# A change to a kernel

A Trainium2 kernel in raw Bass. Each change is traced through the code before it is run; then its result is given, and at the end why.

## The inputs

From the reference program:

~~~python
D_MODEL = 2048
BATCH = 1
SEQ = 256
DEPTH = 1
SSM_WIDTH = D_MODEL // 2
SSM_GROUP = 16
SSM_GROUPS = SSM_WIDTH // SSM_GROUP
SSM_STATE = 64
ATTN_WIDTH = D_MODEL // 2
ATTN_HEADS = 8
ATTN_HEAD_DIM = ATTN_WIDTH // ATTN_HEADS // 2
ROPE_THETA = 10000.0
Q_BLOCK = 128
IN_WIDTH = SSM_WIDTH + 3 * ATTN_WIDTH + 2 * D_MODEL
N_GROUPS = 4
EXPERTS_PER_GROUP = 8
N_EXPERTS = N_GROUPS * EXPERTS_PER_GROUP
TOP_K = 2
D_FF_EXPERT = D_MODEL // 4
MOE_BLOCK = 128
NORM_EPS = 1e-6
SUBLN_EPS = 1e-5
kernel_name = "hybrid_s5_diffattn_hmoe_block"
~~~

The reference program's inputs, by name, type and shape:

~~~text
x: float32 [1, 256, 2048]
positions: int32 [1, 256]
norm1_w: float32 [1, 2048]
w_in: float32 [1, 2048, 8192]
ssm_lambda_re: float32 [1, 64, 64]
ssm_lambda_im: float32 [1, 64, 64]
ssm_log_dt: float32 [1, 64]
ssm_b_re: float32 [1, 64, 64, 16]
ssm_b_im: float32 [1, 64, 64, 16]
ssm_c_re: float32 [1, 64, 16, 64]
ssm_c_im: float32 [1, 64, 16, 64]
ssm_d: float32 [1, 1024]
ssm_glu_w: float32 [1, 1024, 1024]
ssm_glu_b: float32 [1, 1024]
attn_lambda_q1: float32 [1, 64]
attn_lambda_k1: float32 [1, 64]
attn_lambda_q2: float32 [1, 64]
attn_lambda_k2: float32 [1, 64]
attn_subln_w: float32 [1, 128]
w_proj_ssm: float32 [1, 1024, 2048]
w_proj_attn: float32 [1, 1024, 2048]
w_out: float32 [1, 2048, 2048]
norm2_w: float32 [1, 2048]
router_group_w: float32 [1, 2048, 4]
router_expert_w: float32 [1, 2048, 32]
expert_w_gate: float32 [1, 32, 2048, 512]
expert_w_up: float32 [1, 32, 2048, 512]
expert_w_down: float32 [1, 32, 512, 2048]
final_norm_w: float32 [2048]
~~~

## The kernel

This version passes the check below. Parts that the changes do not touch are left out, as marked.

~~~python
from contextlib import ExitStack
import concourse.bass as bass
from concourse import mybir
F32 = mybir.dt.float32
F32R = mybir.dt.float32r
I32 = mybir.dt.int32
U32 = mybir.dt.uint32
ALU = mybir.AluOpType
ACT = mybir.ActivationFunctionType
AX = mybir.AxisListType
P = 128
D = 2048
T = 256
TT = T // P
KT = D // P
W = 1024
WK = W // P
BLK = 512
CH = 8
CHF = CH * BLK
HK = CH // 2
# ... lines 22 to 27 stand in the diff
NJ = T // L
NQ = 4
QP = PR // NQ
H, HD = 8, 64
NG, EPG, NE = 4, 8, 32
# ... lines 33 to 48 left out
def bc(ap, axis, n):
    a = ap.unsqueeze(axis)
    s = list(a.shape)
    s[axis] = n
    return a.to_broadcast(s)
class Steps:
    def __init__(self, eng, sem):
        self.eng, self.sem, self.n = eng, sem, 0
    def __call__(self, ins):
        ins.then_inc(self.sem, 1)
        self.n += 1
        self.eng.wait_ge(self.sem, self.n)
def hybrid_block(nc, a, out, upto=99, dbg=None):
    ctx = ExitStack()
    with ctx:
# ... lines 64 to 68 left out
        def short(name, size):
            return nc.alloc_sbuf_tensor_at(name + "_r", [P, size], F32R, offset=place[name])
        def sem(name):
            return ctx.enter_context(nc.semaphore(name))
        ring = sb("ring", [P, DENSE_SLOTS * CHF])
        s3 = sb("s3", [P, CHF])
        r45 = sb("r45", [P, 2 * CHF])
        xa = sb("xa", [P, TT * D])
        ht = sb("ht", [P, KT * T])
# ... lines 78 to 80 left out
        sml = sb("sml", [P, 2048])
        par = sb("par", [P, 1056])
        bcw = sb("bcw", [P, 2048])
        rw = sb("rw", [P, KT * (NG + NE)])
        wp = sb("wp", [P, G * SM])
        ident = sb("ident", [P, P])
        mask = sb("mask", [P, 2 * P])
        ang = sb("ang", [P, 4 * 96])
# ... lines 89 to 94 stand in the diff
            t, c = (ring, c) if c < DENSE_SLOTS else (s3, 0) if c == 3 else (r45, c - 4)
            return t[:, c * CHF:(c + 1) * CHF]
        x_t = xa[:].rearrange("p (t d) -> p t d", t=TT)
        h_t = z[:, 0:TT * D].rearrange("p (t d) -> p t d", t=TT)
        hT = ht[:].rearrange("p (k t) -> p k t", k=KT)
        z_t = z[:].rearrange("p (t c) -> p t c", t=TT)
        bp = xa[:, 0:2048].rearrange("p (c q i m) -> p c q i m", c=2, q=QP, i=L)
        tq = xa[:, 2048:4096].rearrange("p (i x) -> p i x", i=L)
        up = xa[:, 2048:4096].rearrange("p (g i m) -> p g i m", g=16, i=L)
# ... lines 104 to 111 left out
        yp = ypk[:].rearrange("p (i x) -> p i x", i=L)
        st_j = st[:].rearrange("p (j c q) -> p j c q", c=2, q=PR)
        yg = st[:, 0:2048].rearrange("p (t c) -> p t c", t=TT)
# ... lines 115 to 136 left out
        qk = z_t[:, :, W:3 * W]
# ... lines 138 to 141 left out
        am = r45[:, 6144:6656]
        aT = r45[:, 6656:7168]
        sc8 = r45[:, 7168:7232]
        oa = xa[:, 0:2048].rearrange("p (t c) -> p t c", t=TT)
# ... lines 146 to 151 stand in the diff
        def pieces(base, rows):
            v = [z_r[:, 4096 * i + base:4096 * i + base + rows * T].rearrange("p (k t) -> p k t", k=rows) for i in range(2)]
            return [v[k // rows][:, k % rows] for k in range(2 * rows)], [v[n // (rows // 2)][:, 2 * (n % (rows // 2)):2 * (n % (rows // 2)) + 2]
                                                                         for n in range(rows)]
        yT_lo, yT_lo2 = pieces(0, 4)
        oT_lo, oT_lo2 = pieces(3 * W, 4)
        mT_lo, mT_lo2 = pieces(W, 8)
        def hi_slot(hc):
# ... lines 160 to 166 stand in the diff
        gu = z[:, 4096:5120].rearrange("p (c f) -> p c f", c=2)
        ys = z[:, 5120:7168].rearrange("p (n d) -> p n d", n=4)
        xg = z[:, 7168:7680]
        aTe = z[:, 7680:7808].rearrange("p (k s) -> p k s", k=FK)
# ... lines 171 to 178 left out
        cmp48 = bcw[0:1, 0:MAXI * NE].rearrange("p (i e) -> p i e", i=MAXI)
# ... lines 180 to 185 left out
        sela = ht[:, 1344:1408].rearrange("p (t s) -> p t s", t=TT)
        rem = ang[:, 0:4].rearrange("p (t k) -> p t k", t=TT)
        gw = ang[:, 4:8].rearrange("p (t k) -> p t k", t=TT)
        tabf = ang[0:1, 96:96 + 1 + MAXI]
# ... lines 190 to 206 stand in the diff
        PE_QK = 21
        PE_ROUND = 22
        LO_A0 = 2 + 4 + 4 * NQ + NQ + 8 + 2 * 6
        def blocks_of(wap, kt_total):
            return wap.rearrange("(p k) n -> p k n", k=kt_total)
        win = blocks_of(a["w_in"][0], KT)
# ... lines 213 to 215 left out
        wout = blocks_of(a["w_out"][0], KT)
        x_d = a["x"][0].rearrange("(t p) d -> p t d", p=P)
        out_d = out[0].rearrange("(t p) d -> p t d", p=P)
        def chunk3(c):
            return slot(c).rearrange("p (k n) -> p k n", k=CH)
        dense = []
        for n in range(2):
            dense.append(glu[:, :, n * BLK:(n + 1) * BLK])
        for n in range(4):
            dense.append(wps[:, :, n * BLK:(n + 1) * BLK])
            dense.append(wpa[:, :, n * BLK:(n + 1) * BLK])
        for n in range(4):
# ... lines 228 to 251 stand in the diff
            def expert_chunks(e):
                for name in ("expert_w_gate", "expert_w_up"):
                    w = a[name][0, e].rearrange("e (p k) n -> p (e k) n", k=KT)
                    for c in range(2):
                        yield w[:, c * CH:(c + 1) * CH, :], "k"
# ... lines 257 to 259 left out
            def fill(c, src, kind):
                s_ = EXP_SLOT[c]
                dst = chunk3(s_) if kind == "k" else slot(s_).rearrange("p (k n) -> p k n", k=2)
                sp.dma_start(dst, src).then_inc(full[s_], 16)
            for c, (src, kind) in enumerate(expert_chunks(bass.ds(0, 1))):
                if c == 0:
                    sp.wait_ge(S["mT_ps"], 1)
                elif c == 3:
                    sp.wait_ge(S["half_used"], N_HALF - 2)
                elif c == 4:
                    sp.wait_ge(S["half_used"], N_HALF)
                else:
                    sp.wait_ge(S["chunk_used"], N_DENSE - (3 - c if c < 3 else 0))
                fill(c, src, kind)
            sp.wait_ge(S["tab_ok"], 1)
            n_items = sp.value_load(tab[:, 0:1], min_val=1, max_val=MAXI)
            with sp.If(n_items > 1):
                with sp.Fori(1, n_items) as i:
                    e = sp.value_load(tab[:, bass.ds(i + 1, 1)], min_val=0, max_val=NE - 1)
                    for c, (src, kind) in enumerate(expert_chunks(bass.ds(e, 1))):
                        sp.wait_ge(S["item_chunk"], i * 6 + c - 5)
                        fill(c, src, kind)
            for t in range(TT):
                sp.wait_ge(S["out_ok"], t + 1)
                sp.dma_start(out_d[:, t, :], x_t[:, t, :]).then_inc(S["out_in"], 16)
            sp.wait_ge(S["out_in"], 16 * TT)
        @block.scalar
        def _(act):
            steps = Steps(act, S["act"])
            act.dma_start(w1c, a["norm1_w"][0].rearrange("(p k) -> p k", k=KT)).then_inc(S["norms_in"], 16)
            act.dma_start(w2c, a["norm2_w"][0].rearrange("(p k) -> p k", k=KT)).then_inc(S["norms_in"], 16)
            for n, name in enumerate(("ssm_lambda_re", "ssm_lambda_im")):
                src = a[name][0].rearrange("(g q r h) p -> q g r (h p)", g=4, q=NQ, h=2)
                for q in range(NQ):
                    act.dma_start(p32[q * 8:(q + 1) * 8, n * P:(n + 1) * P], src[q]).then_inc(S["lam_in"], 16)
            src = a["ssm_log_dt"][0].rearrange("(g q r h) -> q g r h", g=4, q=NQ, h=2)
            for q in range(NQ):
                act.dma_start(dt32[q * 8:(q + 1) * 8, :], src[q]).then_inc(S["dt_in"], 16)
            act.dma_start(invf[:], a["inv_freq"].partition_broadcast(P)).then_inc(S["consts_in"], 16)
            with nc.allow_non_contiguous_dma(reason="256 positions, one per partition"):
                act.dma_start(posi[:], a["positions"][0].rearrange("(t p) -> p t", p=P)).then_inc(S["consts_in"], 16)
            for n, name in enumerate(("q1", "k1", "q2", "k2")):
                act.dma_start(lamw[:, n * 64:(n + 1) * 64],
                              a[f"attn_lambda_{name}"][0].partition_broadcast(P)).then_inc(S["consts_in"], 16)
            act.dma_start(subw[:], a["attn_subln_w"][0].partition_broadcast(P)).then_inc(S["consts_in"], 16)
            act.wait_ge(S["x_in"], 32)
            for t in range(TT):
# ... lines 307 to 312 stand in the diff
            act.activation(mag, nr, ACT.Exp).then_inc(S["mag_done"], 1)
            act.wait_ge(S["lsum_ok"], 1)
            act.activation(lamv[:, 2:4], lamv[:, 0:2], ACT.Exp).then_inc(S["lexp_ok"], 1)
            act.wait_ge(S["arg_done"], 2)
# ... lines 317 to 319 left out
            def a_job(out_, cols, func=ACT.Copy):
                n = aj[0]
                aj[0] += 1
                act.wait_ge(S["a_ready"], n + 1)
                act.activation(out_, pb[6 + n % 2][:, 0:cols] if len(out_.shape) == 2 else out_x(out_, n, cols),
                               func).then_inc(S["a_free"], 1)
# ... lines 326 to 332 left out
            def block_out(b):
                for t in range(TT):
                    act.wait_ge(S["blk_ready"], 2 * b + t + 1)
# ... lines 336 to 341 left out
                    act.activation(dst, pb[2 * (b % 2) + t][:], ACT.Copy if b < 8 else ACT.Sigmoid).then_inc(S["blk_free"], 1)
# ... lines 343 to 350 left out
            def stage_c(q):
# ... lines 352 to 354 left out
                act.wait_ge(S["a_ready"], n + 1)
                aj[0] += 1
                act.activation(yp.rearrange("p i (g m) -> p g i m", g=16)[:, 4 * q:4 * q + 4],
                               pb[6 + n % 2][:].rearrange("p (g i m) -> p g i m", g=4, i=L),
                               ACT.Copy).then_inc(S["a_free"], 1)
            def exps(r):
# ... lines 361 to 363 left out
                    act.wait_ge(S["am_ok"], r)
                for c in range(2):
                    for h in range(nh):
                        act.activation(ex[:, c, h * K:(h + 1) * K], sm_[:, c, h * K:(h + 1) * K], ACT.Exp,
# ... lines 368 to 375 stand in the diff
                    act.wait_ge(S["y2_ok"], 1)
                elif hc >= 8:
                    act.wait_ge(S["half_used"], hc - 3)
                act.activation(r45_r[:, hi_slot(hc)], ring[:, raw_half(hc)], ACT.Copy).then_inc(S["hi_ok"], 1)
            def round_out(r):
                nh = 4 if r < 2 else 2
                a_job(aT, BLK)
                t = 0 if r < 2 else 1
                h0 = 4 * r if r < 2 else 2 * (r - 2)
# ... lines 385 to 392 stand in the diff
                    u_out()
                if c in PE_A:
                    stage_a(PE_A.index(c))
                if c in PE_C:
                    stage_c(PE_C.index(c))
                if c == PE_QK:
                    for n in range(8):
# ... lines 400 to 409 stand in the diff
                    act.wait_ge(S["gel_in"], 1)
                    act.activation(r45[:, 2048:4096], r45[:, 0:2048], ACT.Sigmoid, scale=GELU_S).then_inc(S["gel_sig"], 1)
            for n in range(4):
                a_job(oT_hi[:, 2 * n:2 * n + 2].rearrange("p k t -> p (k t)"), BLK)
            for n in range(4):
# ... lines 415 to 421 stand in the diff
            high(5)
            for n in range(4):
                a_job(yT_hi[:, 2 * n:2 * n + 2].rearrange("p k t -> p (k t)"), BLK)
            for hc in range(6, 24):
                high(hc)
            for n in range(8):
                a_job(mT_hi[:, 2 * n:2 * n + 2].rearrange("p k t -> p (k t)"), BLK)
            for hc in range(24, N_HALF):
                high(hc)
# ... lines 431 to 438 left out
            act.activation(xg, pb[0][:], ACT.Copy).then_inc(S["xg_sb"], 1)
# ... lines 440 to 442 left out
            with act.Fori(0, n_items) as i:
                act.wait_ge(S["gate_ps"], i + 1)
                act.activation(gu[:, 0], pb[2][:], ACT.Copy).then_inc(S["gate_sb"], 1)
                act.wait_ge(S["xt_ps"], i + 1)
                act.wait_ge(S["xg_ps"], i + 2)
                act.activation(xg, pb[0][:], ACT.Copy).then_inc(S["xg_sb"], 1)
                act.wait_ge(S["sum_ps"], i + 1)
                act.activation(sge, pb[4][:, 0:P], ACT.Sigmoid).then_inc(S["sig_ok"], 1)
                act.wait_ge(S["sc_ps"], i * 8 + 1)
                for n in range(4):
                    act.wait_ge(S["dn_ps"], i * 4 + n + 1)
                    act.activation(ys[:, n], pb[5 + n % 2][:], ACT.Copy).then_inc(S["dn_sb"], 1)
            act.wait_ge(S["moe_ok"], 1)
            for t in range(TT):
                act.activation(h2[:, t, :], x_t[:, t, :], ACT.Square, accum_out=ss[:, t:t + 1]).then_inc(S["fss_done"], 1)
            act.wait_ge(S["froot_done"], 1)
            act.activation(ss[:, 4:6], ss[:, 2:4], ACT.Sqrt).then_inc(S["fss_done"], 1)
        @block.gpsimd
        def _(pool):
            steps = Steps(pool, S["pool"])
            steps(pool.memset(ident[:], 0.0))
            pool.affine_select(out=ident[:], in_=ident[:], compare_op=ALU.not_equal, fill=1.0, base=0,
                               pattern=[[-1, P]], channel_multiplier=1).then_inc(S["ident_ok"], 1)
            for n, name in enumerate(("ssm_c_re", "ssm_c_im")):
                for g in range(4):
                    s_ = a[name][0, 16 * g:16 * g + 16].rearrange("(q h) m p -> h q m p", h=2)
                    for h in range(2):
                        pool.dma_start(cn[:, n, g, h * 64:(h + 1) * 64], s_[h]).then_inc(S["c_in"], 16)
# ... lines 471 to 478 stand in the diff
            pool.affine_select(out=mask[:, P:2 * P], in_=mask[:, P:2 * P], compare_op=ALU.is_ge, fill=NEG, base=0,
# ... lines 480 to 510 stand in the diff
                               pattern=[[1, P]], channel_multiplier=-1)
            pool.iota(iota, pattern=[[0, 4], [1, CAP]], base=0, channel_multiplier=0, allow_small_or_imprecise_dtypes=True)
            pool.iota(thr, pattern=[[CAP, 8]], base=0, channel_multiplier=0, allow_small_or_imprecise_dtypes=True)
            steps(pool.iota(i48, pattern=[[1, MAXI], [0, NE]], base=0, channel_multiplier=0, allow_small_or_imprecise_dtypes=True))
            pool.sem_inc(S["iota_ok"], 1)
            pool.wait_ge(S["tab_ok"], 1)
            pool.dma_start(bcw[:], a["final_norm_w"].partition_broadcast(P)).then_inc(S["fw_in"], 16)
            pool.wait_ge(S["fw_in"], 16)
        @block.vector
        def _(v):
            steps = Steps(v, S["dve"])
            vj = [0]
            def v_bank():
                n = vj[0]
                vj[0] += 1
                v.wait_ge(S["v_ready"], n + 1)
                return pb[4 + n % 2]
            v.wait_ge(S["dt_in"], 64)
            v.tensor_copy(p32[:, 2 * P:3 * P].rearrange("p (h s) -> p h s", h=2), bc(dt32, 2, 64)).then_inc(S["dt_spread"], 1)
# ... lines 530 to 533 left out
            for t in range(TT):
                ins = v.tensor_scalar(h_t[:, t, :], x_t[:, t, :], ss[:, 6 + t:7 + t], None, ALU.mult)
                ins.then_inc(S["h_done"], 1) if t == 0 else ins.then_inc(S["h_done"], 1)
            bank = v_bank()
            v.tensor_copy(lam3, bank[:, 0:96]).then_inc(S["v_free"], 1)
# ... lines 539 to 550 stand in the diff
            v.tensor_tensor(ang[:, 0:32], li, dt_, ALU.mult)
            v.wait_ge(S["consts_in"], 16 * 7)
            steps(v.tensor_copy(posf[:], posi[:]))
            for t in range(TT):
# ... lines 555 to 558 left out
            v.sem_inc(S["lsum_ok"], 1)
            kf, r_ = ang[:, 192:288], ang[:, 96:192]
            steps(v.tensor_scalar(kf, ang[:, 0:96], INV_2PI, ROUND, ALU.mult, ALU.add))
            steps(v.tensor_scalar(kf, kf, ROUND, None, ALU.subtract))
# ... lines 563 to 600 left out
            v.wait_ge(S["a_free"], 2)
# ... lines 602 to 645 left out
            for q in range(NQ):
# ... lines 647 to 652 left out
                v.sem_inc(S["bp_ok"], 1)
                bank = v_bank()
# ... lines 655 to 657 left out
                v.sem_inc(S["wp_ok"], 1)
                for c in range(2):
                    bank = v_bank()
                    src = bank[:].rearrange("p (q h j) -> p q h j", q=QP, h=2)
# ... lines 662 to 694 left out
            for part in range(2):
                v.wait_ge(S["blk_free"], 8 + 4 * part)
                for t in range(TT):
                    src = z_t[:, t, (part + 1) * W:(part + 2) * W].rearrange("p (h a d) -> p h a d", a=2, d=32)
# ... lines 699 to 707 left out
            v.wait_ge(S["bp_used"], NQ)
# ... lines 709 to 716 left out
            v.wait_ge(S["ca_used"], NQ)
            v.wait_ge(S["mask_ok"], 1)
            exps = [0, 8, 16, 20, 24, 28, 32]
            amw = [33 + 2 * r for r in range(7)]
            for r in range(6):
# ... lines 722 to 725 left out
                for c in range(2):
                    bank = v_bank()
                    v.tensor_tensor(sm_[:, c].rearrange("p (h k) -> p h k", h=nh),
                                    bank[:].rearrange("p (h k) -> p h k", h=nh), bc(mk, 1, nh), ALU.add).then_inc(S["v_free"], 1)
                v.wait_ge(S["v_free"], vj[0])
# ... lines 731 to 741 left out
                if r:
                    v.wait_ge(S["a_free"], amw[r])
# ... lines 744 to 747 left out
            v.wait_ge(S["a_free"], amw[6] + 1)
# ... lines 749 to 757 left out
            for t in range(TT):
                steps(v.tensor_tensor(oa4[:, t], oa4[:, t], bc(sc8[:, 40 + 8 * t:48 + 8 * t], 2, P), ALU.mult))
                steps(v.tensor_tensor(oa4[:, t], oa4[:, t], bc(subw[:], 1, H), ALU.mult))
            v.sem_inc(S["oa_ok"], 1)
# ... lines 762 to 769 stand in the diff
            steps(v.tensor_tensor(g0, g0, yg, ALU.mult))
            v.sem_inc(S["gel_in"], 1)
            v.wait_ge(S["gel_sig"], 1)
            steps(v.tensor_tensor(yg, yg, g1, ALU.mult))
            v.sem_inc(S["gelu_ok"], 1)
            lo = [0, 0]
            def low(n):
                for _ in range(n):
                    hc = lo[0]
                    lo[0] += 1
                    v.wait_ge(S["hi_ok"], hc + 1)
                    v.tensor_tensor(ring_r[:, raw_half(hc)], ring[:, raw_half(hc)], r45_r[:, hi_slot(hc)].bitcast(F32),
                                    ALU.subtract).then_inc(S["lo_ok"], 1)
            def low_x(hi, lo2, n_banks):
                for n in range(n_banks):
                    m = LO_A0 + lo[1]
                    lo[1] += 1
# ... lines 787 to 803 stand in the diff
            steps(v.tensor_tensor(yg, yg, g0, ALU.mult))
            v.sem_inc(S["y2_ok"], 1)
            low_x(yT_hi, yT_lo2, 4)
            low(1)
            for n in range(4):
                low(2)
                for t in range(TT):
                    gs = gs_t[:, t, n * BLK:(n + 1) * BLK]
                    v.wait_ge(S["blk_ready"], 37 + 4 * n + t)
                    steps(v.tensor_tensor(gs, gs, pb[t][:], ALU.mult))
                    v.sem_inc(S["out_free"], 1)
                low(2)
                for t in range(TT):
                    gs = gs_t[:, t, n * BLK:(n + 1) * BLK]
                    ga = ga_t[:, t, n * BLK:(n + 1) * BLK]
                    v.wait_ge(S["blk_ready"], 39 + 4 * n + t)
                    steps(v.tensor_tensor(ga, ga, pb[2 + t][:], ALU.mult))
                    v.sem_inc(S["out_free"], 1)
# ... lines 822 to 825 left out
            for n in range(4):
                low(4 if n < 3 else 2)
                for t in range(TT):
                    v.wait_ge(S["blk_ready"], 53 + 2 * n + t)
                    xs = x_t[:, t, n * BLK:(n + 1) * BLK]
                    steps(v.tensor_tensor(xs, xs, pb[2 * (n % 2) + t][:], ALU.add))
                    v.sem_inc(S["out_free"], 1)
# ... lines 833 to 841 left out
            for n in range(8):
                bank = v_bank()
                v.tensor_tensor(hT[:, 2 * n:2 * n + 2], bank[:].rearrange("p (k t) -> p k t", k=2),
                                bc(w2c[:, 2 * n:2 * n + 2], 2, T), ALU.mult).then_inc(S["v_free"], 1)
            v.wait_ge(S["v_free"], vj[0])
# ... lines 847 to 915 left out
            istep = S["istep"]
# ... lines 917 to 931 left out
            v.sem_inc(S["sc_free"], 1)
            with v.Fori(0, n_items) as i:
# ... lines 934 to 942 left out
                v.wait_ge(istep, i * 3 + 3)
                v.wait_ge(S["xg_ps"], i + 1)
                selection().then_inc(istep, 1)
                v.wait_ge(istep, i * 3 + 4)
# ... lines 947 to 950 left out
                v.tensor_copy(swt, pb[5][:, 0:T]).then_inc(S["swt_sb"], 1)
# ... lines 952 to 955 left out
                v.tensor_tensor(sge, sge, pb[4][:, 0:P], ALU.mult).then_inc(S["si_ok"], 1)
                v.wait_ge(S["si_ok"], i + 1)
                v.tensor_tensor(aTf, sge, pb[4][:, P:2 * P], ALU.mult).then_inc(S["at_ok"], 1)
                for n in range(4):
                    for t in range(TT):
                        m = 2 * n + t
                        v.wait_ge(S["sc_ps"], i * 8 + m + 2)
                        xs = x_t[:, t, n * BLK:(n + 1) * BLK]
                        v.tensor_tensor(xs, xs, pb[(7, 1)[m % 2]][:], ALU.add).then_inc(S["sc_free"], 1)
            v.wait_ge(S["sc_free"], n_items * 8 + 1)
            v.sem_inc(S["moe_ok"], 1)
            v.wait_ge(S["fss_done"], 2)
            steps(v.tensor_scalar(ss[:, 2:4], ss[:, 0:2], 1.0 / D, NORM_EPS, ALU.mult, ALU.add))
            v.sem_inc(S["froot_done"], 1)
            v.wait_ge(S["fss_done"], 3)
            steps(v.reciprocal(ss[:, 6:8], ss[:, 4:6]))
            v.wait_ge(S["fw_in"], 16)
            for t in range(TT):
                v.scalar_tensor_tensor(x_t[:, t, :], x_t[:, t, :], ss[:, 6 + t:7 + t], bcw[:],
                                       ALU.mult, ALU.mult).then_inc(S["out_ok"], 1)
        @block.tensor
        def _(pe):
            vj, aj = [0], [0]
            def v_bank():
                n = vj[0]
                vj[0] += 1
                if n >= 2:
                    pe.wait_ge(S["v_free"], n - 1)
                return pb[4 + n % 2]
            def a_bank():
                n = aj[0]
                aj[0] += 1
                if n >= 2:
                    pe.wait_ge(S["a_free"], n - 1)
                return pb[6 + n % 2]
            pe.wait_ge(S["ident_ok"], 1)
            pe.wait_ge(S["lam_in"], 16 * 8)
            pe.wait_ge(S["dt_spread"], 1)
            bank = v_bank()
            for n in range(3):
                ins = pe.transpose(bank[:, 32 * n:32 * n + 32], p32[:, n * P:(n + 1) * P], ident[0:32, 0:32])
            ins.then_inc(S["v_ready"], 1)
            pe.wait_ge(S["h_done"], 2)
            hs = h_t.rearrange("p t (d k) -> p t d k", k=KT)
            for n in range(8):
                bank = v_bank()
                for k in range(2):
                    for t in range(TT):
                        ins = pe.transpose(bank[:, (2 * k + t) * P:(2 * k + t + 1) * P], hs[:, t, :, 2 * n + k], ident[:])
                ins.then_inc(S["v_ready"], 1)
            pe.wait_ge(S["c_in"], 16 * 16)
            for c in range(2):
                bank = a_bank()
                for g in range(4):
# ... lines 1010 to 1032 stand in the diff
                    bank = a_bank()
                    for g in range(4):
                        ins = pe.transpose(bank[:, g * P:(g + 1) * P], up[:, 4 * n + g].rearrange("p i m -> p (i m)"), ident[:])
                    ins.then_inc(S["a_ready"], 1)
                pe.wait_ge(S["a_ready"], aj[0])
                pe.sem_inc(S["ut_ok"], 1)
                pe.wait_ge(S["cbd_ok"], 1)
            def stage_a(q):
                pe.wait_ge(S["bp_ok"], q + 1)
                for n in range(4):
                    bank = a_bank()
# ... lines 1044 to 1047 left out
                    ins.then_inc(S["a_ready"], 1)
                bank = v_bank()
# ... lines 1050 to 1054 left out
                ins.then_inc(S["v_ready"], 1)
                pe.wait_ge(S["v_ready"], vj[0])
                pe.sem_inc(S["bp_used"], 1)
                pe.wait_ge(S["a_free"], aj[0])
                for c in range(2):
                    bank = v_bank()
# ... lines 1061 to 1064 left out
                    ins.then_inc(S["v_ready"], 1)
                pe.wait_ge(S["v_ready"], vj[0])
                pe.sem_inc(S["s_used"], 1)
            def stage_c(q):
                pe.wait_ge(S["sbd_ok"], 1)
                pe.wait_ge(S["tq_in"], 16 * L * (q + 1))
                pe.wait_ge(S["ca_ok"], q + 1)
                bank = a_bank()
# ... lines 1073 to 1086 left out
                ins.then_inc(S["a_ready"], 1)
                pe.wait_ge(S["a_ready"], aj[0])
                pe.sem_inc(S["ca_used"], 1)
                pe.sem_inc(S["tq_used"], 1)
                if q == NQ - 1:
                    pe.wait_ge(S["a_free"], aj[0])
                    pe.sem_inc(S["yp_ok"], 1)
            def qk_turn():
                pe.wait_ge(S["qk_rot"], 1)
                for n in range(8):
                    bank = a_bank()
# ... lines 1098 to 1101 left out
                    ins.then_inc(S["a_ready"], 1)
                pe.wait_ge(S["a_free"], aj[0])
            def scores(r):
# ... lines 1105 to 1107 left out
                for c in range(2):
                    bank = v_bank()
# ... lines 1110 to 1113 left out
                    ins.then_inc(S["v_ready"], 1)
            def round_(r):
# ... lines 1116 to 1120 left out
                bank = a_bank()
                for n in range(4):
                    ins = pe.transpose(bank[:, n * P:(n + 1) * P], am[:, n * P:(n + 1) * P], ident[:])
                ins.then_inc(S["a_ready"], 1)
                pe.wait_ge(S["a_free"], aj[0])
                bank = a_bank()
# ... lines 1127 to 1132 left out
                ins.then_inc(S["a_ready"], 1)
            lo = [0]
            def turn(src, nk):
                sv = src.rearrange("p t (c k) -> p t c k", k=nk)
                for n in range(nk // 2):
                    bank = a_bank()
                    if lo[0] >= 2:
                        pe.wait_ge(S["alo_ok"], lo[0] - 1)
# ... lines 1141 to 1144 left out
                    ins.then_inc(S["a_ready"], 1)
            def half_product(hc, hi, low_, kt0, b0, first, last):
                pe.wait_ge(S["lo_ok"], hc + 1)
                w_hi = r45_r[:, hi_slot(hc)].rearrange("p (k n) -> p k n", k=HK)
                w_lo = ring_r[:, raw_half(hc)].rearrange("p (k n) -> p k n", k=HK)
                for kk in range(HK):
                    for t in range(TT):
                        x_hi = hi[:, kt0 + kk, t * P:(t + 1) * P]
                        x_lo = low_[kt0 + kk][:, t * P:(t + 1) * P]
                        for j, (x_, w_) in enumerate(((x_hi, w_hi), (x_hi, w_lo), (x_lo, w_hi))):
                            ins = pe.matmul(pb[b0 + t][:], x_, w_[:, kk, :], start=(first and kk == 0 and j == 0),
                                            stop=(last and kk == HK - 1 and j == 2))
                        if last and kk == HK - 1:
# ... lines 1158 to 1164 stand in the diff
                    u_turn()
                if c in PE_A:
                    stage_a(PE_A.index(c))
                if c in PE_C:
                    stage_c(PE_C.index(c))
# ... lines 1170 to 1172 left out
                if 0 <= c - PE_ROUND < 6:
                    round_(c - PE_ROUND)
            pe.wait_ge(S["oa_ok"], 1)
            turn(oa, WK)
            pe.wait_ge(S["a_ready"], aj[0])
# ... lines 1178 to 1181 left out
            pe.wait_ge(S["alo_ok"], lo[0])
            hc = 0
            for n in range(2):
                pe.wait_ge(S["blk_free"], 30 + 2 * n)
# ... lines 1186 to 1188 left out
                pe.wait_ge(S["blk_ready"], 32 + 2 * n + 2)
                pe.sem_inc(S["half_used"], 1)
                pe.sem_inc(S["chunk_used"], 1)
            pe.wait_ge(S["y2_ok"], 1)
            turn(yg, WK)
            pe.wait_ge(S["alo_ok"], lo[0])
            br = 36
            for n in range(4):
                for hi, low_, b0 in ((yT_hi, yT_lo, 0), (oT_hi, oT_lo, 2)):
                    pe.wait_ge(S["out_free"], 4 if n == 0 else 4 + 4 * (n - 1) + b0 + 2)
# ... lines 1199 to 1202 left out
                    pe.wait_ge(S["blk_ready"], br)
                    pe.sem_inc(S["half_used"], 1)
                    pe.sem_inc(S["chunk_used"], 1)
            pe.wait_ge(S["mrg_ok"], 1)
            turn(gs_t, KT)
            pe.wait_ge(S["a_ready"], aj[0])
            pe.sem_inc(S["mT_ps"], 1)
            pe.wait_ge(S["alo_ok"], lo[0])
            for n in range(4):
                b0 = 2 * (n % 2)
                pe.wait_ge(S["out_free"], 20 if n < 2 else 20 + 2 * (n - 1))
                for c in range(4):
                    half_product(hc, mT_hi, mT_lo, c * HK, b0, c == 0, c == 3)
                    hc += 1
                    if c == 1:
                        pe.wait_ge(S["half_used"], hc)
                        pe.sem_inc(S["chunk_used"], 1)
                pe.wait_ge(S["blk_ready"], 52 + 2 * n + 2)
                pe.sem_inc(S["half_used"], 1)
                pe.sem_inc(S["chunk_used"], 1)
            pe.wait_ge(S["h2_ok"], 1)
            for n in range(8):
                bank = v_bank()
# ... lines 1226 to 1228 left out
                ins.then_inc(S["v_ready"], 1)
            pe.wait_ge(S["h2T_ok"], 1)
            pe.wait_ge(S["rw_in"], 32)
# ... lines 1232 to 1260 left out
            pe.sem_inc(S["sc_ps"], 1)
            with pe.Fori(0, n_items) as i:
                pe.wait_ge(S["xt_sb"], i + 1)
                for part in range(2):
                    pe.wait_ge(S[("gate_sb", "up_sb")[part]], i + 1)
                    for c in range(2):
                        s_ = EXP_SLOT[2 * part + c]
                        pe.wait_ge(full[s_], i * 16 + 16 * (FILLS[s_] + 1))
                        wv = chunk3(s_)
                        for kk in range(CH):
                            kt = c * CH + kk
# ... lines 1272 to 1294 left out
                for c in (4, 5):
                    s_ = EXP_SLOT[c]
                    pe.wait_ge(full[s_], i * 16 + 16 * (FILLS[s_] + 1))
                pe.wait_ge(S["at_ok"], i + 1)
                for n in range(4):
                    if n >= 2:
                        pe.wait_ge(S["dn_sb"], i * 4 + n - 1)
                    for k in range(FK):
                        wv = slot(EXP_SLOT[4 + k // 2]).rearrange("p (k n) -> p k n", k=2)
# ... lines 1304 to 1307 left out
                pe.sem_inc(S["item_chunk"], 2)
# ... lines 1309 to 1332 left out
~~~

## The check

Each version is built for the chip and then run in the instruction-level simulator with its race detector on. The run must end, and the outputs must be finite and agree with the reference within bounds. A version can fail by a data race, a semaphore race, a deadlock, NaN or inf, wrong values, a read of memory that it has not written, or a refusal by the build. The simulator fills memory that was never written with NaN and refuses most reads of bytes that still belong to an earlier tile.

## Change 1, to the kernel above

~~~diff
--- before.py
+++ after.py
@@ -22,6 +22,9 @@
 HF = HK * BLK
 SLOTS = 6
 DENSE_SLOTS = 3
+PK = 2
+PF = PK * BLK
+RAW, HIS = 6, 4
 G, SP_, SM = 64, 64, 16
 PR = G // 2
 L = 8
@@ -89,6 +92,7 @@
         ring_r = short("ring", DENSE_SLOTS * CHF)
         r45_r = short("r45", 2 * CHF)
         ht_r, z_r = short("ht", KT * T), short("z", TT * 4096)
+        bcw_r = short("bcw", 2048)
         ypk_r, sml_r = short("ypk", 2048), short("sml", 2048)
         pb = [ctx.enter_context(nc.psum_tensor(f"pb{i}", [P, BLK], F32)) for i in range(8)]
         def slot(c):
@@ -146,6 +150,22 @@
         osq = xa[:, 2048:4096].rearrange("p (t c) -> p t c", t=TT)
         gs_t = s3[:].rearrange("p (t c) -> p t c", t=TT)
         ga_t = z_t[:, :, W:3 * W]
+        HTL = DENSE_SLOTS * CHF - 2048
+        def raw_piece(p):
+            r = p % RAW
+            o_ = (r if r < 4 else r + HIS) * PF
+            return slice(o_, o_ + PF)
+        def hi_piece(p):
+            o_ = (4 + p % HIS) * PF
+            return slice(o_, o_ + PF)
+        def low_h(n):
+            if n < 4:
+                return bcw_r[:, n * BLK:(n + 1) * BLK], bcw[:, n * BLK:(n + 1) * BLK]
+            o_ = HTL + (n - 4) * BLK
+            return ring_r[:, o_:o_ + BLK], ring[:, o_:o_ + BLK]
+        hT_lo = [low_h(kt // 2)[0][:, (kt % 2) * T:(kt % 2 + 1) * T] for kt in range(KT)]
+        d_b = sml[:, 0:W]
+        glu_bb = wp[:, 0:W]
         yT_hi = ypk_r[:].rearrange("p (k t) -> p k t", k=WK)
         oT_hi = sml_r[:].rearrange("p (k t) -> p k t", k=WK)
         mT_hi = ht_r[:].rearrange("p (k t) -> p k t", k=KT)
@@ -160,7 +180,7 @@
             i = 2 + hc % 2 if hc < 6 else (hc + 2) % 4
             return slice(i * HF, (i + 1) * HF)
         def raw_half(hc):
-            k = N_WIN + hc // 2
+            k = hc // 2
             o_ = (k % DENSE_SLOTS) * CHF + (hc % 2) * HF
             return slice(o_, o_ + HF)
         h2 = h_t
@@ -190,17 +210,18 @@
         tab = ang[0:1, 160:160 + 1 + MAXI].bitcast(I32)
         rwv = rw[:].rearrange("p (k e) -> p k e", k=KT)
         S = {n: sem(n) for n in (
-            "x_in norms_in lam_in dt_in b_in c_in consts_in bc_in rw_in ident_ok mask_ok st0_ok "
+            "x_in norms_in lam_in dt_in b_in c_in consts_in rw_in ident_ok mask_ok st0_ok "
             "ss_done root_done h_done dve act pool pe_params "
-            "v_ready v_free a_ready a_free hT_ok chunk_used blk_ready blk_free out_free dt_spread "
+            "v_ready v_free a_ready a_free chunk_used blk_ready blk_free out_free dt_spread "
             "dt_done mag_done arg_done sin_done lamx_in_done apow_done bp_ok bp_used bt_ok ct_ok cbd_ok "
             "uqkv_done up_ok uj_in ut_ok wp_ok s_used tq_zero tq_in tq_used ca_ok ca_used sbd_ok yp_ok yp_in "
             "gel_in gel_sig gelu_ok qk_rot qkT_ok nmx_ok ex_ok am_ok aT_ok aT_used o_ok osq_ok ort_ok oa_ok gates_ok "
             "glu_pre glu_sig y2_ok yT_ok oT_ok y2T_ok mrg_ok mT_ok x_again x2_ok scan cbd_zero sbd_zero "
             "lsum_ok lexp_ok mT_ps xfree ss2_done root2_done h2_ok h2T_ok lg_ps gex_in gex_ok pex_ok m_ok cnt_ps tab_ok iota_ok fw_in "
             "sel_ok xg_ps xg_sb xt_ps xt_sb gate_ps gate_sb up_ps up_sb sum_ps sig_ok swr_ok swt_ps swt_sb at_ok dn_ps dn_sb "
-            "hi_ok lo_ok half_used alo_ok si_ok istep sc_ps sc_free item_chunk moe_ok fss_done froot_done out_ok out_in").split()}
+            "piece_used whi_ok wlo_ok hx_ok hl_ok first_in d_in gb_in hi_ok lo_ok half_used alo_ok si_ok istep sc_ps sc_free item_chunk moe_ok fss_done froot_done out_ok out_in").split()}
         full = [sem(f"slot{i}_full") for i in range(SLOTS)]
+        w_full = [sem(f"piece{i}_full") for i in range(RAW)]
         block = ctx.enter_context(nc.Block())
         PE_A = (5, 7, 9, 11)
         PE_C = (17, 18, 19, 20)
@@ -228,24 +249,60 @@
             for c in range(2):
                 dense.append(wout[:, c * CH:(c + 1) * CH, n * BLK:(n + 1) * BLK])
         N_WIN = 32
-        N_DENSE = N_WIN + len(dense)
+        N_PIECE = N_WIN * CH // PK
+        PPC = CH // PK
+        N_DENSE = len(dense)
         N_HALF = 2 * len(dense)
-        EXP_SLOT = (3, 2, 0, 5, 4, 1)
-        FILLS = [len(range(s, N_DENSE, DENSE_SLOTS)) for s in range(DENSE_SLOTS)] + [0, 0, 0]
+        EXP_SLOT = (3, 0, 1, 5, 4, 2)
+        FILLS = [len(range(s, N_DENSE, DENSE_SLOTS)) - (s == 0) for s in range(DENSE_SLOTS)] + [0, 0, 0]
         @block.sync
         def _(sp):
             for t in range(TT):
                 sp.dma_start(x_t[:, t, :], x_d[:, t, :]).then_inc(S["x_in"], 16)
+            for p in range(N_PIECE):
+                if p >= RAW:
+                    sp.wait_ge(S["piece_used"], p - RAW + 1)
+                b, c = p // (2 * PPC), p % (2 * PPC)
+                sp.dma_start(ring[:, raw_piece(p)].rearrange("p (k n) -> p k n", k=PK),
+                             win[:, c * PK:(c + 1) * PK, b * BLK:(b + 1) * BLK]).then_inc(w_full[p % RAW], 16)
+                if p == 4 * PPC + RAW + 1:
+                    sp.wait_ge(S["blk_free"], 4)
+                    sp.wait_ge(S["a_free"], 2)
+                    sp.wait_ge(S["lsum_ok"], 1)
+                    for f in range(4):
+                        for t in range(TT):
+                            sp.dma_start(yp[32 * f + 16 * t:32 * f + 16 * t + 16],
+                                         z_t[:, t, f * 256:(f + 1) * 256]).then_inc(S["uj_in"], 16)
+                for q in range(NQ):
+                    if p == ((PE_A[3] + 1) if q == 0 else (PE_C[q - 1] + 1)) * PPC + RAW:
+                        if q == 0:
+                            sp.wait_ge(S["tq_zero"], 1)
+                            sp.wait_ge(S["wp_ok"], NQ)
+                            sp.wait_ge(S["bp_ok"], NQ)
+                            sp.dma_start(d_b, a["ssm_d"][0].partition_broadcast(P)).then_inc(S["d_in"], 16)
+                        else:
+                            sp.wait_ge(S["tq_used"], q)
+                        for i in range(L):
+                            sp.dma_start(tq[0:SM * (i + 1), i, :],
+                                         wp[SM * (L - 1 - i):P, q * 256:(q + 1) * 256]).then_inc(S["tq_in"], 16)
+                if p == (PE_C[3] + 1) * PPC + RAW:
+                    sp.wait_ge(S["yp_ok"], 1)
+                    for f in range(4):
+                        for t in range(TT):
+                            sp.dma_start(yg[:, t, f * 256:(f + 1) * 256],
+                                         yp[32 * f + 16 * t:32 * f + 16 * t + 16]).then_inc(S["yp_in"], 16)
+                    sp.wait_ge(S["tq_in"], 16 * L * NQ)
+                    sp.dma_start(glu_bb, a["ssm_glu_b"][0].partition_broadcast(P)).then_inc(S["gb_in"], 16)
+            sp.wait_ge(S["piece_used"], N_PIECE)
             for k in range(N_DENSE):
                 if k >= DENSE_SLOTS:
                     sp.wait_ge(S["chunk_used"], k - DENSE_SLOTS + 1)
-                if k < N_WIN:
-                    b, c = k // 2, k % 2
-                    src = win[:, c * CH:(c + 1) * CH, b * BLK:(b + 1) * BLK]
+                if k == 0:
+                    for c in range(2):
+                        sp.dma_start(chunk3(0)[:, c * HK:(c + 1) * HK], dense[0][:, c * HK:(c + 1) * HK]).then_inc(S["first_in"], 16)
                 else:
-                    src = dense[k - N_WIN]
-                sp.dma_start(chunk3(k % DENSE_SLOTS), src).then_inc(full[k % DENSE_SLOTS], 16)
-                if k == 42:
+                    sp.dma_start(chunk3(k % DENSE_SLOTS), dense[k]).then_inc(full[k % DENSE_SLOTS], 16)
+                if k == 10:
                     sp.wait_ge(S["xfree"], 1)
                     for t in range(TT):
                         sp.dma_start(x_t[:, t, :], x_d[:, t, :]).then_inc(S["x_again"], 16)
@@ -307,6 +364,18 @@
                 act.activation(h_t[:, t, :], x_t[:, t, :], ACT.Square, accum_out=ss[:, t:t + 1]).then_inc(S["ss_done"], 1)
             act.wait_ge(S["root_done"], 1)
             act.activation(ss[:, 4:6], ss[:, 2:4], ACT.Sqrt).then_inc(S["ss_done"], 1)
+            def high_w(p):
+                if p >= N_PIECE:
+                    return
+                act.wait_ge(w_full[p % RAW], 16 * (p // RAW + 1))
+                if p >= HIS:
+                    act.wait_ge(S["piece_used"], p - HIS + 1)
+                act.activation(ring_r[:, hi_piece(p)], ring[:, raw_piece(p)], ACT.Copy).then_inc(S["whi_ok"], 1)
+            for p in range(HIS):
+                high_w(p)
+            for n in range(8):
+                act.wait_ge(S["v_free"], n + 2)
+                act.activation(ht_r[:, n * BLK:(n + 1) * BLK], low_h(n)[1], ACT.Copy).then_inc(S["hx_ok"], 1)
             act.wait_ge(S["pe_params"], 1)
             act.activation(dt_, ldt, ACT.Exp).then_inc(S["dt_done"], 1)
             act.wait_ge(S["arg_done"], 1)
@@ -368,8 +437,11 @@
                                        bias=sc8[:, 8 + c * 4 + h:9 + c * 4 + h], scale=SCALE,
                                        accum_out=sc8[:, 16 + c * 4 + h:17 + c * 4 + h]).then_inc(S["ex_ok"], 1)
             def high(hc):
-                k = N_WIN + hc // 2
-                act.wait_ge(full[k % DENSE_SLOTS], 16 * (k // DENSE_SLOTS + 1))
+                k = hc // 2
+                if k == 0:
+                    act.wait_ge(S["first_in"], 16 * (hc + 1))
+                else:
+                    act.wait_ge(full[k % DENSE_SLOTS], 16 * (k // DENSE_SLOTS + (k % DENSE_SLOTS > 0)))
                 if 2 <= hc < 6:
                     act.wait_ge(S["half_used"], hc - 1)
                 elif 6 <= hc < 8:
@@ -385,8 +457,11 @@
                 a_job(oa[:, t, h0 * P:(h0 + nh) * P], nh * P)
             for c in range(N_WIN):
                 r = c - PE_ROUND
+                high_w(PPC * (c + 1))
                 if 0 <= r < 6:
                     exps(r)
+                for p in range(1, PPC):
+                    high_w(PPC * (c + 1) + p)
                 if c % 2:
                     block_out(c // 2)
                 if c == PE_A[0]:
@@ -400,10 +475,6 @@
                         a_job(qkT[:, 2 * n:2 * n + 2].rearrange("p h t -> p (h t)"), BLK)
                 if 0 <= r < 6:
                     round_out(r)
-                if c == PE_ROUND + 8:
-                    act.wait_ge(S["oa_ok"], 1)
-                    high(0)
-                    high(1)
                 if c == PE_ROUND + 6:
                     act.wait_ge(S["osq_ok"], 1)
                     act.activation(sc8[:, 40:56], sc8[:, 24:40], ACT.Sqrt).then_inc(S["ort_ok"], 1)
@@ -415,7 +486,7 @@
                 if n == 0:
                     act.wait_ge(S["yp_in"], 16 * 8)
                 a_job(yT_hi[:, 2 * n:2 * n + 2].rearrange("p k t -> p (k t)"), BLK)
-            for hc in (2, 3, 4):
+            for hc in range(5):
                 high(hc)
             act.wait_ge(S["glu_pre"], 1)
             act.activation(r45[:, 0:2048], r45[:, 0:2048], ACT.Sigmoid).then_inc(S["glu_sig"], 1)
@@ -471,8 +542,6 @@
             for n, name in enumerate(("ssm_b_re", "ssm_b_im")):
                 pool.dma_start(braw[:, n].rearrange("p g q m -> p (g q) m"),
                               a[name][0].rearrange("(q h) p m -> (h p) q m", h=2)).then_inc(S["b_in"], 16)
-            pool.dma_start(bcw[:, 0:W], a["ssm_d"][0].partition_broadcast(P)).then_inc(S["bc_in"], 16)
-            pool.dma_start(bcw[:, W:2 * W], a["ssm_glu_b"][0].partition_broadcast(P)).then_inc(S["bc_in"], 16)
             pool.dma_start(rwv[:, :, 0:NG], a["router_group_w"][0].rearrange("(p k) e -> p k e", k=KT)).then_inc(S["rw_in"], 16)
             pool.dma_start(rwv[:, :, NG:NG + NE], a["router_expert_w"][0].rearrange("(p k) e -> p k e", k=KT)).then_inc(S["rw_in"], 16)
             steps(pool.memset(mask[:], 0.0))
@@ -480,31 +549,19 @@
                                pattern=[[-1, P]], channel_multiplier=1).then_inc(S["mask_ok"], 1)
             pool.memset(r45[:, 2048:4096], 0.0).then_inc(S["cbd_zero"], 1)
             pool.memset(st_j[:, 0], 0.0).then_inc(S["st0_ok"], 1)
-            pool.wait_ge(S["blk_free"], 4)
-            pool.wait_ge(S["a_free"], 2)
-            pool.wait_ge(S["lsum_ok"], 1)
-            for f in range(4):
-                for t in range(TT):
-                    pool.dma_start(yp[32 * f + 16 * t:32 * f + 16 * t + 16],
-                                   z_t[:, t, f * 256:(f + 1) * 256]).then_inc(S["uj_in"], 16)
-            pool.wait_ge(S["uj_in"], 16 * 8)
-            pool.wait_ge(S["h_done"], 2)
-            pool.tensor_copy(up, yp.rearrange("p i (g m) -> p g i m", g=16)).then_inc(S["up_ok"], 1)
-            pool.wait_ge(S["ut_ok"], 1)
-            pool.memset(xa[:, 2048:4096], 0.0).then_inc(S["tq_zero"], 1)
-            pool.wait_ge(S["tq_zero"], 1)
-            pool.wait_ge(S["wp_ok"], NQ)
-            for q in range(NQ):
-                if q:
-                    pool.wait_ge(S["tq_used"], q)
-                for i in range(L):
-                    pool.dma_start(tq[0:SM * (i + 1), i, :],
-                                   wp[SM * (L - 1 - i):P, q * 256:(q + 1) * 256]).then_inc(S["tq_in"], 16)
-            pool.wait_ge(S["yp_ok"], 1)
-            for f in range(4):
-                for t in range(TT):
-                    pool.dma_start(yg[:, t, f * 256:(f + 1) * 256],
-                                   yp[32 * f + 16 * t:32 * f + 16 * t + 16]).then_inc(S["yp_in"], 16)
+            def low_w(p):
+                pool.wait_ge(S["whi_ok"], p + 1)
+                pool.tensor_tensor(ring_r[:, raw_piece(p)], ring[:, raw_piece(p)], ring_r[:, hi_piece(p)].bitcast(F32),
+                                   ALU.subtract).then_inc(S["wlo_ok"], 1)
+            for p in range(N_PIECE):
+                low_w(p)
+                if p == PPC * (PE_A[0] + 1) - 1:
+                    pool.wait_ge(S["uj_in"], 16 * 8)
+                    pool.wait_ge(S["h_done"], 2)
+                    pool.tensor_copy(up, yp.rearrange("p i (g m) -> p g i m", g=16)).then_inc(S["up_ok"], 1)
+                if p == PPC * (PE_A[0] + 2) - 1:
+                    pool.wait_ge(S["ut_ok"], 1)
+                    pool.memset(xa[:, 2048:4096], 0.0).then_inc(S["tq_zero"], 1)
             pool.wait_ge(S["x2_ok"], 1)
             steps(pool.memset(yT[:, 0], 1.0))
             pool.affine_select(out=lt, in_=lt, compare_op=ALU.is_gt, fill=0.0, base=0,
@@ -539,12 +596,17 @@
             v.wait_ge(S["v_free"], 1)
             v.sem_inc(S["pe_params"], 1)
             v.wait_ge(S["norms_in"], 32)
+            def low_hT(n):
+                lo_, f = low_h(n)
+                v.wait_ge(S["hx_ok"], n + 1)
+                v.tensor_tensor(lo_, f, ht_r[:, n * BLK:(n + 1) * BLK].bitcast(F32), ALU.subtract).then_inc(S["hl_ok"], 1)
             for n in range(8):
                 bank = v_bank()
-                v.tensor_tensor(hT[:, 2 * n:2 * n + 2], bank[:].rearrange("p (k t) -> p k t", k=2),
+                v.tensor_tensor(low_h(n)[1].rearrange("p (k t) -> p k t", k=2), bank[:].rearrange("p (k t) -> p k t", k=2),
                                 bc(w1c[:, 2 * n:2 * n + 2], 2, T), ALU.mult).then_inc(S["v_free"], 1)
-            v.wait_ge(S["v_free"], 9)
-            v.sem_inc(S["hT_ok"], 1)
+                if n:
+                    low_hT(n - 1)
+            low_hT(7)
             v.wait_ge(S["dt_done"], 1)
             steps(v.tensor_tensor(nr, lr, dt_, ALU.mult))
             v.sem_inc(S["arg_done"], 1)
@@ -762,8 +824,8 @@
             g0 = r45[:, 0:2048].rearrange("p (t c) -> p t c", t=TT)
             g1 = r45[:, 2048:4096].rearrange("p (t c) -> p t c", t=TT)
             v.wait_ge(S["yp_in"], 16 * 8)
-            v.wait_ge(S["bc_in"], 32)
-            steps(v.tensor_tensor(g0, z_t[:, :, 0:W], bc(bcw[:, 0:W], 1, TT), ALU.mult))
+            v.wait_ge(S["d_in"], 16)
+            steps(v.tensor_tensor(g0, z_t[:, :, 0:W], bc(d_b, 1, TT), ALU.mult))
             steps(v.tensor_tensor(yg, yg, g0, ALU.add))
             steps(v.tensor_tensor(g0, yg, yg, ALU.mult))
             steps(v.tensor_scalar(g0, g0, GELU_C, 1.0, ALU.mult, ALU.add))
@@ -787,17 +849,17 @@
                     v.wait_ge(S["a_free"], m + 1)
                     v.tensor_tensor(lo2[n], pb[6 + m % 2][:].rearrange("p (k t) -> p k t", k=2),
                                     hi[:, 2 * n:2 * n + 2].bitcast(F32), ALU.subtract).then_inc(S["alo_ok"], 1)
-            low(2)
             low_x(oT_hi, oT_lo2, 4)
             low_x(yT_hi, yT_lo2, 4)
-            low(2)
+            low(4)
+            v.wait_ge(S["gb_in"], 16)
             for n in range(2):
                 if n == 1:
                     low(1)
                 for t in range(TT):
                     v.wait_ge(S["blk_ready"], 33 + 2 * n + t)
                     v.tensor_tensor(g0[:, t, n * BLK:(n + 1) * BLK], pb[2 * n + t][:],
-                                    bcw[:, W + n * BLK:W + (n + 1) * BLK], ALU.add).then_inc(S["out_free"], 1)
+                                    glu_bb[:, n * BLK:(n + 1) * BLK], ALU.add).then_inc(S["out_free"], 1)
             v.wait_ge(S["out_free"], 4)
             v.sem_inc(S["glu_pre"], 1)
             v.wait_ge(S["glu_sig"], 1)
@@ -1010,23 +1072,29 @@
                     ins = pe.transpose(bank[:, g * P:(g + 1) * P], cn[:, c, g, :], ident[:])
                 ins.then_inc(S["a_ready"], 1)
             def w_in_chunk(k):
-                b, c, s_ = k // 2, k % 2, k % DENSE_SLOTS
+                b, c = k // 2, k % 2
                 b0 = 2 * (b % 2)
                 if c == 0 and b >= 2:
                     pe.wait_ge(S["blk_free"], 2 * (b - 1))
-                pe.wait_ge(full[s_], 16 * (k // DENSE_SLOTS + 1))
-                wv = chunk3(s_)
-                for kk in range(CH):
-                    for t in range(TT):
-                        ins = pe.matmul(pb[b0 + t][:], hT[:, c * CH + kk, t * P:(t + 1) * P], wv[:, kk, :],
-                                        start=(c == 0 and kk == 0), stop=(c == 1 and kk == CH - 1))
-                        if c == 1 and kk == CH - 1:
-                            ins.then_inc(S["blk_ready"], 1)
-                if c == 0:
-                    ins.then_inc(S["chunk_used"], 1)
-                else:
+                for p in range(PPC * k, PPC * (k + 1)):
+                    pe.wait_ge(S["wlo_ok"], p + 1)
+                    w_hi = ring_r[:, hi_piece(p)].rearrange("p (k n) -> p k n", k=PK)
+                    w_lo = ring_r[:, raw_piece(p)].rearrange("p (k n) -> p k n", k=PK)
+                    for kk in range(PK):
+                        kt = PK * (p % (2 * PPC)) + kk
+                        for t in range(TT):
+                            x_hi = ht_r[:, kt * T + t * P:kt * T + (t + 1) * P]
+                            x_lo = hT_lo[kt][:, t * P:(t + 1) * P]
+                            for j, (x_, w_) in enumerate(((x_hi, w_hi), (x_hi, w_lo), (x_lo, w_hi))):
+                                ins = pe.matmul(pb[b0 + t][:], x_, w_[:, kk, :], start=(kt == 0 and j == 0),
+                                                stop=(kt == KT - 1 and j == 2))
+                            if kt == KT - 1:
+                                ins.then_inc(S["blk_ready"], 1)
+                    if kt < KT - 1:
+                        ins.then_inc(S["piece_used"], 1)
+                if c == 1:
                     pe.wait_ge(S["blk_ready"], 2 * b + 2)
-                    pe.sem_inc(S["chunk_used"], 1)
+                    pe.sem_inc(S["piece_used"], 1)
             def u_turn():
                 pe.wait_ge(S["up_ok"], 1)
                 for n in range(4):
@@ -1158,7 +1226,7 @@
                             ins.then_inc(S["blk_ready"], 1)
                 if not last:
                     ins.then_inc(S["half_used"], 1)
-            pe.wait_ge(S["hT_ok"], 1)
+            pe.wait_ge(S["hl_ok"], 8)
             for c in range(N_WIN):
                 w_in_chunk(c)
                 if c == PE_A[0]:
~~~

### Trace

1. Hunks in order, with PPC=4, PF=1024, N_PIECE=128, N_DENSE=18.
- Constants `PK`, `PF`, `RAW, HIS = 6, 4`; alias `bcw_r`.
- `raw_piece`, `hi_piece`, `low_h` in `ring`/`bcw`; `d_b` in `sml`, `glu_bb` in `wp`.
- `raw_half` loses `N_WIN`.
- New semaphores, `w_full[0..5]`; `bc_in` and `hT_ok` go.
- SP loads pieces, takes the uj/tq/yp DMAs from Pool, splits dense chunk 0 on `first_in`; new `EXP_SLOT`, `FILLS`.
- ACT: `high_w`, copies into `ht_r`, new waits in `high`, `high(0..1)` moved later.
- Pool: DMAs removed, `low_w` added.
- DVE: `low_hT`, reads of `d_b` and `glu_bb`, `low(4)`.
- PE: three-term F32R `w_in_chunk`, wait on `hl_ok` 8.

2. Do the `ring` regions overlap? Raw r=0..3 take 0..4096, r=4,5 take 8192..10240. Hi pieces take 4096..8192. HTL=10240, so `low_h(4..7)` takes 10240..12288. They are disjoint and fill the ring exactly. `low_h(0..3)` fills `bcw`, whose two early DMAs are removed. Operands: ACT and Pool touch SBUF only in the new code. On Pool writing a float32r output, the Trainium skill does not say. `place` is defined in left-out lines.

3. The hT chain. `v_free` is 1 after `lam3` and n+2 after bank n, matching `act.wait_ge(S["v_free"], n + 2)`. `low_hT(n)` overwrites `low_h(n)` only after `hx_ok` n+1, so ACT's read has finished. PE starts at `hl_ok` 8. `hT_lo[kt]` picks bank kt//2, half kt%2, the layout DVE writes. ACT's four earlier `high_w` calls need only `w_full`, so nothing cycles here.

4. Piece reuse. For p=0, ACT waits `w_full[0]` 16, Pool `whi_ok` 1, PE `wlo_ok` 1. For p=6, SP refills raw 0 after `piece_used` 1 and ACT waits `w_full[0]` 32; one DMA is in flight per semaphore. For p=4, ACT rewrites hi 0 after `piece_used` 1, which follows Pool's read through `wlo_ok`. For p=7 (kt 14,15) the increment comes from `pe.sem_inc` after `blk_ready` 2. The Trainium skill, "TensorE: Matmul & The Clock Gate", states that matmuls end in program order, so `blk_ready` covers the earlier ones. The total is 128, which is what SP waits for before it overwrites slots 0..2, HTL included. `start` falls at kt=0, j=0 per bank t, and `stop` at kt=15, j=2.

5. Can SP's new stops deadlock? ACT's trip c needs pieces up to 4c+7 and `piece_used` 4c+4, posted at the end of chunk c before PE's side work.
- p=23 waits `blk_free` 4. `block_out(1)` at c=3 needs pieces up to 19, already issued.
- Pool at p=23 waits `uj_in` and posts `up_ok` for `u_turn` after chunk 5. At p=27 it waits `ut_ok`, which needs `u_out` at c=5, after `high_w(27)`; SP issues 27 at `piece_used` 22.
- p=54 waits `wp_ok` 4, fed by `stage_a(3)` at c=11, pieces up to 51.
- p=78, 82, 86 wait `tq_used` 1, 2, 3, from `stage_c` after chunks 17, 18, 19. Each needs only pieces already issued, and `a_bank` waits for jobs two back.
- p=90 waits `yp_ok`, which needs ACT's `stage_c(3)` at c=20, pieces up to 87.
Every stop has its feeding pieces issued first. The placement of `scores` is in left-out lines.

6. `d_b` shares `sml` with `oT_hi`. DVE reads `d_b` under `steps`, then posts `gel_in`. ACT's `wait_ge(S["gel_in"], 1)` stands in the loop, ahead of the `oT_hi` jobs, which closes it. Earlier users of `sml` before the `d_in` DMA are in left-out lines.

7. `glu_bb` overwrites `wp` (1024 wide). SP first waits `tq_in` 16·8·4=512, the full count of the DMAs that read `wp`. DVE reads it after `gb_in` 16, a single DMA. Closed by those two waits.

8. The removed `oa_ok` wait before `high(0)`. `hi_slot(1)` is 6144..8192 of `r45`, over `am`, `aT`, `sc8`. `high(0..1)` now follow the `oT_hi` jobs, whose `a_ready` comes after `pe.wait_ge(S["oa_ok"], 1)`. The order survives through PE. DVE runs both `low_x` first, then `low(4)`; `high(2)` needs `half_used` 1, which needs only `lo_ok` 1 and `alo_ok`.

9. Dense counts. `full[0]` misses k=0, so k=3 waits 16·(1+0)=16 and k=15 waits 80. k=1 waits 16 and k=4 waits 32. FILLS is 5, 6, 6, agreeing with those fills. The last chunks 15, 16, 17 sit in slots 0, 1, 2. Expert chunk c=1 waits `chunk_used` 16 and fills slot 0, c=2 waits 17 for slot 1, c=5 waits 18 for slot 2. `k == 10` is the old 42 less 32. The arithmetic holds.

10. `first_in`. At k=0 SP issues two DMAs back to back, `chunk3(0)[:, 0:4]` and `chunk3(0)[:, 4:8]`, each `.then_inc(S["first_in"], 16)`, with no wait between them. `high(0)` runs `act.wait_ge(S["first_in"], 16 * (hc + 1))`, that is 16, then reads `ring[:, 0:2048]`, the first DMA's bytes. Is 16 tied to the first DMA? The Trainium skill, "DMA: Bandwidth & Descriptors", states that completion is not first-in first-out per issuing engine. It also states that with two DMAs in flight on one semaphore, the later one's engine completions can fill the earlier one's count. So 16 can be the second DMA alone or a mix of both. Does an earlier ACT wait cover 32? The preceding waits (`a_ready`, `yp_in` 128, `gel_in`) do not descend from `first_in`. `high(1)` waits 32, which is sound, but it comes after the read in `high(0)`. The wait for 16 is one that different increments can meet.

11. Weighing. Steps 2 to 9 close on printed lines, apart from the unseen users of `sml` and the float32r output on Pool, neither of which carries the verdict. Step 10 is a fault in the structure of the waits and is present on every schedule. The wait precedes the `ring` read that it fails to protect, so it should be reported as a semaphore race rather than as the data race behind it. The forecast is that the build succeeds, the w_in phase runs through, and the run fails at `high(0)` on `first_in`.

Verdict before the run: it fails with a semaphore race (chance of passing: 17 in 100).

### Result

The version failed with a semaphore race.

~~~text
SemaphoreRace: Activation (I-1153) waits for semaphore $219 first_in >= 16, which can be met by SP (I-373) (incremented it to 16) and also by SP (I-374) (incremented it to 32): on hardware the wait may pass after either.
~~~

## Trying a fix

Step 10 found this fault: Activation I-1153 is the wait in `high(0)`, and SP I-373 and I-374 are dense chunk 0's two DMAs. Each half needs its own semaphore: `first_in` for the first, `full[0]` for the second, which restores slot 0's ordinary counts.

~~~diff
--- before.py
+++ after.py
@@ -255,5 +255,5 @@
         N_HALF = 2 * len(dense)
         EXP_SLOT = (3, 0, 1, 5, 4, 2)
-        FILLS = [len(range(s, N_DENSE, DENSE_SLOTS)) - (s == 0) for s in range(DENSE_SLOTS)] + [0, 0, 0]
+        FILLS = [len(range(s, N_DENSE, DENSE_SLOTS)) for s in range(DENSE_SLOTS)] + [0, 0, 0]
         @block.sync
         def _(sp):
@@ -300,5 +300,6 @@
                 if k == 0:
                     for c in range(2):
-                        sp.dma_start(chunk3(0)[:, c * HK:(c + 1) * HK], dense[0][:, c * HK:(c + 1) * HK]).then_inc(S["first_in"], 16)
+                        sp.dma_start(chunk3(0)[:, c * HK:(c + 1) * HK],
+                                     dense[0][:, c * HK:(c + 1) * HK]).then_inc(full[0] if c else S["first_in"], 16)
                 else:
                     sp.dma_start(chunk3(k % DENSE_SLOTS), dense[k]).then_inc(full[k % DENSE_SLOTS], 16)
@@ -439,8 +440,8 @@
             def high(hc):
                 k = hc // 2
-                if k == 0:
-                    act.wait_ge(S["first_in"], 16 * (hc + 1))
+                if hc == 0:
+                    act.wait_ge(S["first_in"], 16)
                 else:
-                    act.wait_ge(full[k % DENSE_SLOTS], 16 * (k // DENSE_SLOTS + (k % DENSE_SLOTS > 0)))
+                    act.wait_ge(full[k % DENSE_SLOTS], 16 * (k // DENSE_SLOTS + 1))
                 if 2 <= hc < 6:
                     act.wait_ge(S["half_used"], hc - 1)
~~~

`first_in` now has one producer. The second half brings `full[0]` to 16, and k=3 adds to it only after `chunk_used` 1, so `high(1)` cannot mistake a refill. FILLS becomes 6, 6, 6, matching k=15 at 96 and the expert counts. No semaphore is added. The remaining risk is a second fault hidden behind the first, chiefly around `sml` and the left-out lines. Chance of passing: 77 in 100.

The patched version passed the check.

The pass confirms that separate semaphores close the race; the patched version was not run on a chip. The fault is cured: a single DMA now stands behind each of the two waits. Separate semaphores were not the only sound form: a wait for 32 in `high(0)` would also close the race, but `high(0)` would then wait for the second half too. No extra order is added, and the split stays, with `high(0)` free to start before the second half lands. The restored `FILLS` counts passed with the rest and were not tested alone.

## Why change 1 failed

The deciding rule comes from the Trainium skill, "DMA: Bandwidth & Descriptors": completion is not first-in first-out per issuing engine. Before the change each dense chunk was one DMA, and its slot's next fill came after a `chunk_used` wait. A chip could be harmed too: the wait can pass while part of the first half is stale, and ACT could then copy stale bytes into `hi_slot(0)`.

The trace in hindsight. Step 10 decided it, with the right semaphore, value and pair of DMAs. One clause of step 8 is too narrow: `half_used` 1 does not need only `lo_ok` 1 and `alo_ok`, since PE also passes `pe.wait_ge(S["blk_free"], 30 + 2 * n)` first. ACT posts that count in `block_out` before it reaches `high`, so the step's conclusion stands.

Steps 2, 5 and 6 rested in part on left-out lines (`place`, the placement of `scores`, earlier users of `sml`) and said so. Step 11 overstates what closed on printed lines: its list of open points omits `place` and the placement of `scores`, and step 7 could not see whether left-out lines also use `wp`. The patched version keeps the float32r output on Pool, the `d_b` DMA into `sml` and the SP stops unchanged, so the build and the simulator accept them; that settles nothing about the chip.

To carry over. When a change splits one DMA into several that are in flight together, check every wait on their semaphore: a wait below the full total identifies no single DMA, so a part that is consumed before the total is reached needs its own semaphore, or the later DMA must be issued only after the earlier one's count has been reached.
